# A change to a kernel

A Trainium2 kernel in Tile. Each change is traced through the code before it is run; then its result is given, and at the end why.

## The inputs

From the reference program:

~~~python
D_MODEL = 1024
BATCH = 1
SEQ = 512
DEPTH = 2
GRID_W = 64
CTX_LEN = 256
HEAD_DIM = 64
ATTN_DIM = D_MODEL // 2
N_Q_HEADS = ATTN_DIM // HEAD_DIM
N_KV_HEADS = N_Q_HEADS // 4
Q_PER_KV = N_Q_HEADS // N_KV_HEADS
KV_DIM = N_KV_HEADS * HEAD_DIM
GMLP_DIM = D_MODEL - ATTN_DIM
GMLP_GROUP_DIM = 128
N_GMLP_GROUPS = GMLP_DIM // GMLP_GROUP_DIM
CHUNK = 128
MIX_DIM = ATTN_DIM + GMLP_DIM
IN_DIM = ATTN_DIM + 2 * KV_DIM + 2 * GMLP_DIM
FF_DIM = 4 * D_MODEL
Q_BLOCK = 128
ROPE_THETA = 10000.0
EPS = 1e-6
N_MOD = 6
kernel_name = "hybrid_gmlp_gqa_prefix_dit"
_drawn_inputs = setup_inputs
def setup_inputs(seed: int = 0) -> dict:
    key = jax.random.key(seed)
    ks = jax.random.split(key, 17)
    f32 = jnp.float32
    nrm = lambda k, shape, s: (jax.random.normal(k, shape, f32) * s)
    gain = lambda k, shape: 1.0 + 0.02 * jax.random.normal(k, shape, f32)
    return {
        "x": nrm(ks[0], (BATCH, SEQ, D_MODEL), 1.0),
        "c": nrm(ks[1], (BATCH, D_MODEL), 1.0),
        "ctx": nrm(ks[2], (BATCH, CTX_LEN, D_MODEL), 1.0),
        "c_ctx": nrm(ks[3], (D_MODEL,), 1.0),
        "w_mod": nrm(ks[4], (DEPTH, D_MODEL, N_MOD * D_MODEL), D_MODEL ** -0.5),
        "b_mod": nrm(ks[5], (DEPTH, N_MOD * D_MODEL), 0.02),
        "norm1_g": gain(ks[6], (DEPTH, D_MODEL)),
        "w_in": nrm(ks[7], (DEPTH, D_MODEL, IN_DIM), D_MODEL ** -0.5),
        "q_norm_g": gain(ks[8], (DEPTH, HEAD_DIM)),
        "k_norm_g": gain(ks[9], (DEPTH, HEAD_DIM)),
        "gmlp_norm_g": gain(ks[10], (DEPTH, GMLP_DIM)),
        "w_spatial": nrm(ks[11], (DEPTH, N_GMLP_GROUPS, CHUNK, CHUNK), CHUNK ** -0.5),
        "b_spatial": gain(ks[12], (DEPTH, N_GMLP_GROUPS, CHUNK)),
        "w_out": nrm(ks[13], (DEPTH, MIX_DIM, D_MODEL), MIX_DIM ** -0.5),
        "norm2_g": gain(ks[14], (DEPTH, D_MODEL)),
        "w_ff1": nrm(ks[15], (DEPTH, D_MODEL, FF_DIM), D_MODEL ** -0.5),
        "w_ff2": nrm(ks[16], (DEPTH, FF_DIM, D_MODEL), FF_DIM ** -0.5),
    }
def setup_inputs(seed=0):
    import zlib
    import numpy as np
    out = dict(_drawn_inputs(seed))
    spreads = {}
    factors = {'ctx': 3.367,
     'norm1_g': 4.145,
     'q_norm_g': 8.0,
     'k_norm_g': 8.0,
     'gmlp_norm_g': 7.095,
     'b_spatial': 7.271,
     'norm2_g': 2.863}
    for name, (base, spread) in spreads.items():
        noise = np.random.default_rng([zlib.crc32(name.encode()), seed]).standard_normal(out[name].shape)
        drawn = base * np.exp(spread * noise) if base else spread * noise
        out[name] = __import__('jax').numpy.asarray(drawn.astype(out[name].dtype))
    for name, factor in factors.items():
        out[name] = (out[name] * factor).astype(out[name].dtype)
    return out
~~~

## The kernel

This version passes the check below. Parts that the changes do not touch are left out, as marked.

~~~python
from contextlib import ExitStack, nullcontext
import numpy as np
import concourse.bass as bass
import concourse.tile as tile
from concourse import mybir
from concourse._compat import with_exitstack
F32 = mybir.dt.float32
F32R = mybir.dt.float32r
I32 = mybir.dt.int32
AF = mybir.ActivationFunctionType
ALU = mybir.AluOpType
AX = mybir.AxisListType
D = 1024
KT = 8
SEQ = 512
CTX = 256
T = SEQ + CTX
DEPTH = 2
HD = 64
EPS = 1e-6
GELU_A = 0.044715
GELU_S = GELU_A * float(np.sqrt(2.0 / np.pi))
PK1 = {"c": (0, 8), "cc": (8, 16), "bmod": (16, 112), "ng": (112, 144), "gn": (144, 152), "ident": (152, 280), "sel": (280, 312)}
PK2 = {"qg": (0, 64), "kg": (64, 128), "bs": (128, 640)}
LATE = (3, None)
PAR = {"KF": 1, "XO": 1, "MS": 3, "KB": 6, "S0": 200.0, "S2": 1.0, "BK": 1, "CS": 0, "S1": 2400.0, "NS": 2, "CX": 0,
       "FM0": 'DA', "FM1": '', "FC": 7, "MP": [0, 1], "YC": [0, 1], "YK": [0], "RM": {}, "WP": ['out1', 'out0'],
       "QP": [1], "R1": [1], "R2": [1], "SK": [0], "VG": [], "VL": [0], "LP": {}, "SQ": 0, "CL": 0, "MQ": 0,
       "FG0": [[0, 1], [2, 3]], "FG1": [[0, 1], [2], [3]], "QK0": 10000.0, "QK1": 9300.0, "TURN0": 3600.0,
       "TURN1": 5800.0, "G0": 13600.0, "G1": 22100.0, "T0": 6600.0, "T1": 7000.0, "TC": 1000.0, "PV0": 3100.0,
       "PV1": 9800.0, "NC": 21600.0, "REL": 4100.0, "MV": 260.0, "NP": 14, "P0": 1600.0, "P1": 3400.0, "PC": 1300.0,
       "N001": 3500.0, "N010": 1800.0, "N011": 2000.0, "N101": 2600.0, "N110": 2000.0, "N111": 3900.0}
def once(fn):
    left = [fn]
    return lambda: left.pop()() if left else None
class Flow:
    def __init__(self):
        self.vt = 0.0
        self.todo = []
        self.n = 0
        self.fillers = []
        self.busy = False
    def defer(self, delay, fn):
        self.n += 1
        self.todo.append((self.vt + delay, self.n, fn))
        self.todo.sort(key=lambda e: e[:2])
    def tick(self, ns=0.0):
        self.vt += ns
        if self.busy:
            return
        self.busy = True
        while self.todo and self.todo[0][0] <= self.vt:
            self.todo.pop(0)[2]()
        self.busy = False
    def fill(self, until):
        while self.vt < until:
            if not self.fillers:
                nxt = min([until] + [e[0] for e in self.todo])
                self.vt = max(self.vt, nxt)
            else:
                try:
                    if next(self.fillers[0]) == "wait":
                        nxt = min([until] + [e[0] for e in self.todo])
                        self.vt = max(self.vt, nxt)
                except StopIteration:
                    self.fillers.pop(0)
            self.tick()
    def fill0(self, until):
        while self.vt < until:
            self.vt = max(self.vt, min([until] + [e[0] for e in self.todo]))
            self.tick()
    def step(self):
        while self.fillers:
            try:
                if next(self.fillers[0]) != "wait":
                    break
                return
            except StopIteration:
                self.fillers.pop(0)
        self.tick()
    def drain(self):
        while self.todo:
            self.fill(self.todo[0][0] + 1e-6)
    def run_fillers(self):
        while self.fillers:
            self.fill(self.vt + 1.0)
FILL0 = "mmoooooooomomom.mom.mom.mom.mo.oo"
EARLY = [f"A{i}" for i in range(7, 3, -1)] + [f"B{i}" for i in range(7)] + ["C0", "C1"] + [f"A{i}" for i in range(7, 3, -1)]
PLAN = (("w0", "w1", "x0", "kv", "A0", "u2", "A1", "A2", "x1", "B0", "B1", "B2"),
        ("u0", "u3", "A0", "A1", "kv", "u1", "u2", "B0", "B1"))
def block_order():
    o = []
    mod = lambda j: [("mod", 0, j, kb) for kb in range(0, 4, 1 if j < 4 else 2)]
    tok = lambda l, g: [("tok", l, g, kb) for kb in range(2)]
    for l in range(DEPTH):
        if l == 0:
            o += mod(0) + mod(2) + tok(0, 0)[:1] + mod(1) + mod(3) + [("ctx",)] * (not PAR["XO"]) + tok(0, 0)[1:] + [("ctx",)] * PAR["XO"]
        else:
            o += tok(l, 0)
        for s in PLAN[l]:
            if s[0] in "uw":
                o.append(("u", l, int(s[1])))
            elif s in ("A0", "B0"):
                o += tok(l, 3 if s == "A0" else 4)
        o += tok(l, 1) + tok(l, 2)
        if LATE[l] is not None:
            o.append(("u", l, LATE[l]))
        if l == 0:
            o += mod(4) + mod(5)
            rest = mod(6) + mod(7) + mod(8) + mod(9) + mod(10) + mod(11)
            n = 0
            for c in FILL0:
                if c == "m":
                    o.append(rest.pop(0))
                elif c == "o":
                    if n % 4 == 0:
                        o.append(("out", 0, 0, n // 4))
                    n += 1
            o += rest
        else:
            o += [("out", l, 0, nb) for nb in range(4)]
        o += [("out", l, 1, nb) for nb in range(4)]
        o += [("ff1", l, m) for m in range(4)]
        for ch in range(8):
            if ch < 7:
                o.append(("ff1", l, ch * 4 + 4))
            o += [("ff2", l, ch, nb) for nb in range(4)]
            if ch < 7:
                o += [("ff1", l, ch * 4 + 4 + i) for i in range(1, 4)]
    return o
@with_exitstack
def trunk(ctx: ExitStack, tc: tile.TileContext, xT, pk1, pk2, rope, wsT, w_mod, w_tok, w_u, w_out, w_ff1, w_ff2, outT):
    nc = tc.nc
    vec, act, pe, pool_e = nc.vector, nc.scalar, nc.tensor, nc.gpsimd
    fl = Flow()
    const = ctx.enter_context(tc.tile_pool(name="const", bufs=1))
    units = ctx.enter_context(tc.tile_pool(name="units", bufs=1))
    ring = ctx.enter_context(tc.tile_pool(name="ring", bufs=1))
    tmp = ctx.enter_context(tc.tile_pool(name="tmp", bufs=1))
    psum = ctx.enter_context(tc.tile_pool(name="psum", bufs=1, space=bass.MemoryType.PSUM))
    seq = [0]
    def nm(s):
        seq[0] += 1
        return f"{s}_{seq[0]}"
    def unit(tag, shape, dt=F32R):
        return units.tile(shape, dt, tag=tag, name=nm(tag))
    def tw(shape, dt=F32):
        return tmp.tile(shape, dt, tag="w", name=nm("w"), bufs=3)
    def tsm(shape, dt=F32):
        return tmp.tile(shape, dt, tag="s", name=nm("s"), bufs=3)
    def tk(shape, dt=F32R):
        return tmp.tile(shape, dt, tag="k", name=nm("k"), bufs=1)
    def small(n, dt=F32, tag="m", bufs=9):
        return tmp.tile([128, n], dt, tag=tag, name=nm(tag), bufs=bufs)
    def pa():
        return psum.tile([128, 1024], F32, tag="a", name=nm("pa"), bufs=2)
    def pb(shape=(128, 512)):
        return psum.tile(list(shape), F32, tag="b", name=nm("pb"), bufs=2)
    def pt(shape=(128, 512)):
        return psum.tile(list(shape), F32, tag="t", name=nm("pt"), bufs=2)
    def mm(out, a, b, start, stop, n):
        pe.matmul(out, a, b, start=start, stop=stop)
        fl.vt += max(n / 2.4, 113.0) + 3.0
    def split(hi, lo, src, eng=None):
        act.copy(hi, src)
        (eng or vec).tensor_tensor(out=lo, in0=src, in1=hi.bitcast(F32), op=ALU.subtract)
    order = block_order()
    dram = {"mod": w_mod, "tok": w_tok, "u": w_u, "out": w_out, "ff1": w_ff1, "ff2": w_ff2}
    state = {"pos": 0, "live": 0, "freed": 0}
    ready = []
    RING = 4
    held = []
    def convert():
        if held:
            split(*held.pop(0))
    def pump():
        while state["live"] < RING and state["pos"] < len(order):
            key = order[state["pos"]]
            if key == ("ctx",):
                for i in range(4):
                    nc.sync.dma_start(X[i][:, :, SEQ:T], xT[i][:, :, SEQ:T])
                state["pos"] += 1
                continue
            src = dram[key[0]]
            for i in key[1:]:
                src = src[i]
            early = EARLY[state["pos"]] if state["pos"] < len(EARLY) else None
            if early:
                raw = unit(early, [128, 1024], F32)
            elif key[0] == "mod":
                two = [ring.tile([128, 1024], F32, tag=t, name=nm(t), bufs=RING) for t in ("hi", "lo")]
                for i in range(2):
                    nc.sync.dma_start(two[i], w_mod[0, key[2], key[3] + i])
                ready.append((key, *two))
                state["pos"] += 1
                state["live"] += 1
                continue
            else:
                raw = ring.tile([128, 1024], F32, tag="raw", name=nm("raw"), bufs=2)
            nc.sync.dma_start(raw, src)
            if key[0] == "mod":
                ready.append((key, raw, None))
                state["pos"] += 1
                continue
            hi = ring.tile([128, 1024], F32R, tag="hi", name=nm("hi"), bufs=RING)
            lo = ring.tile([128, 1024], F32R, tag="lo", name=nm("lo"), bufs=RING)
            if held is None:
                split(hi, lo, raw, pool_e if "%s%d" % key[:2] in PAR["WP"] else vec)
            else:
                held.append((hi, lo, raw))
            ready.append((key, hi, lo))
            state["pos"] += 1
            state["live"] += 1
    def settle():
        state["live"] -= state["freed"]
        state["freed"] = 0
        pump()
    def take(*key):
        if not ready:
            settle()
        k, hi, lo = ready.pop(0)
        assert k == key, (k, key)
        return hi, lo
    def release(n=1):
        state["freed"] += n
        fl.defer(PAR["REL"], settle)
    def rsqrt(v, n, l=0):
        if l:
            y = small(n)
            pool_e.tensor_tensor(out=y, in0=v, in1=mhalf[:, 0:n], op=ALU.pow)
            return y
        yi = small(n, I32)
        vec.tensor_scalar(yi, v.bitcast(I32), -0.5, 1595932665.0, op0=ALU.mult, op1=ALU.add)
        y = yi.bitcast(F32)
        t, r = small(n), small(n)
        vec.tensor_tensor(out=t, in0=y, in1=y, op=ALU.mult)
        vec.scalar_tensor_tensor(out=t, in0=t, scalar=-0.703952253, in1=v, op0=ALU.mult, op1=ALU.mult)
        vec.scalar_tensor_tensor(out=y, in0=t, scalar=1.681914091, in1=y, op0=ALU.add, op1=ALU.mult)
        vec.tensor_tensor(out=t, in0=y, in1=y, op=ALU.mult)
        vec.tensor_tensor(out=r, in0=t, in1=v, op=ALU.mult)
        vec.tensor_scalar(t, r, 0.375, -1.25, op0=ALU.mult, op1=ALU.add)
        vec.tensor_tensor(out=t, in0=t, in1=r, op=ALU.mult)
        vec.scalar_tensor_tensor(out=y, in0=t, scalar=1.875, in1=y, op0=ALU.add, op1=ALU.mult)
        return y
    c1 = const.tile([128, 312], F32, name="c1")
    nc.sync.dma_start(c1, pk1)
    P1 = lambda k: c1[:, PK1[k][0]:PK1[k][1]]
    ident = P1("ident")
    ones = const.tile([128, 128], F32, name="ones")
    pool_e.memset(ones, 1.0)
    mhalf = const.tile([128, 8], F32, name="mhalf")
    pool_e.memset(mhalf, -0.5)
    X = [unit(f"X{i}", [128, 2, T], F32) for i in range(4)]
# ... lines 254 to 256 left out
    sc = const.tile([128, 8, 2], F32, name="silu")
    cin = c1[:, 0:16].rearrange("p (c k) -> p k c", c=2)
    act.activation(sc, cin, AF.Tanh, scale=0.5)
    vec.scalar_tensor_tensor(out=sc, in0=sc, scalar=1.0, in1=cin, op0=ALU.add, op1=ALU.mult)
    vec.tensor_scalar_mul(sc, sc, 0.5)
    S32 = const.tile([128, 8, 32], F32, name="S32")
    vec.tensor_copy(S32.rearrange("p k (r c) -> p k r c", c=2), sc.unsqueeze(2).broadcast_to([128, 8, 16, 2]))
    modT = [const.tile([128, 48, 2], F32, name=f"modT{l}") for l in range(DEPTH)]
    Amod = [[const.tile([128, 8, 2], F32, name=f"A{l}{w}") for w in range(2)] for l in range(DEPTH)]
    def mod_chunk(l, j, lag=1200.0):
        ps = pb()
        ns = PAR["NS"] if j < 4 else 4
        rows = ns * 32
        for kb in range(0, 4, ns // 2):
# ... lines 271 to 282 left out
        def fin():
            p4 = pt((128, 4, 2))
            for a in range(4):
                pe.matmul(p4[a * 32:a * 32 + 32], P1("sel")[0:rows], tr[0:rows].rearrange("p (m a i) -> p a m i", m=4, a=4)[:, a, :, 0:2], start=True, stop=True)
            mod_store(l, j, p4)
# ... lines 288 to 292 left out
    def mod_wide(l):
        raw = tk([128, 2, 512], F32)
        def load(i):
            j, k = divmod(i, KT)
            if j < 12:
                (nc.gpsimd if PAR["MQ"] else nc.sync).dma_start(raw[:, k % 2, :], w_mod[l, j, k // 2][:, (k % 2) * 512:(k % 2) * 512 + 512])
        load(0)
        for j in range(12):
# ... lines 301 to 332 left out
            if nc_ == 1:
                yield
    def mod_store(l, j, src, nc_=2):
        b0 = PK1["bmod"][0] + l * 48 + j * 4
        vec.tensor_tensor(out=modT[l][:, j * 4:j * 4 + 4, 0:nc_], in0=src, in1=c1[:, b0:b0 + 4].unsqueeze(2).broadcast_to([128, 4, nc_]), op=ALU.add)
        if j // 2 in (1, 4):
            w, k0 = (0 if j // 2 == 1 else 1), (j % 2) * 4
            g0 = PK1["ng"][0] + (l * 2 + w) * 8 + k0
            vec.scalar_tensor_tensor(out=Amod[l][w][:, k0:k0 + 4, 0:nc_], in0=modT[l][:, j * 4:j * 4 + 4, 0:nc_], scalar=1.0,
                                     in1=c1[:, g0:g0 + 4].unsqueeze(2).broadcast_to([128, 4, nc_]), op0=ALU.add, op1=ALU.mult)
    cx = kv0 = None
    ET = mybir.EngineType
    EN = {"D": ET.DVE, "P": ET.PE, "A": ET.Activation, "G": ET.Pool}
    def region(name):
        e = PAR["RM"].get(name, "")
        return tc.manual_schedule(engines={EN[c] for c in e}) if e else nullcontext()
    def run(gen):
        for _ in gen:
            fl.tick()
    class Norm:
        def __init__(self, l, w, off, n, cond):
            self.l, self.w, self.off, self.n, self.cond = l, w, off, n, cond
            self.acc = None
            self.tagn = 1 << (2 * l + w)
        def step(self, k):
            off, n = self.off, self.n
            if k == 0:
                tg = "acc0" if off == 0 else "acc1"
                self.acc = tmp.tile([128, n], F32, tag=tg, name=nm(tg), bufs=1)
                act.activation(self.acc, xk(0)[:, off:off + n], AF.Square)
                return
            sq = (tw if self is cx and PAR['SQ'] else tsm)([128, n])
            act.activation(sq, xk(k)[:, off:off + n], AF.Square)
            eng = pool_e if k < 7 and PAR["NP"] & self.tagn or self is cx else vec
            eng.tensor_tensor(out=self.acc, in0=self.acc, in1=sq, op=ALU.add)
# ... lines 368 to 382 left out
        def diag(self, r):
            nt = self.n // 128
            self.dg = tw([128, nt, 128])
            vec.tensor_copy(self.dg, r.unsqueeze(2).broadcast_to([128, nt, 128]))
        def bcast(self):
            self.bc = pt()
            for t in range(self.n // 128):
                pe.transpose(self.bc[:, t * 128:t * 128 + 128], self.dg[:, t, :], ident)
        def apply(self, h, ks=range(KT), between=None):
            l, w, off, n, cond = self.l, self.w, self.off, self.n, self.cond
            B = lambda k: modT[l][:, w * 24 + k, cond:cond + 1]
            def low(k, t):
                (pool_e if k % 2 < PAR['LP'].get('%d%d%d' % (l, w, off // 256), 0) else vec).scalar_tensor_tensor(out=h[k][:, 1, off:off + n], in0=t, scalar=B(k), in1=h[k][:, 0, off:off + n].bitcast(F32), op0=ALU.add, op1=ALU.subtract)
# ... lines 396 to 406 left out
        def finish_later(self, h, d1=None):
            def one():
                self.sums()
                fl.defer(d1 or PAR["N1%d%d" % (self.l, self.w)], two)
            def two():
                self.bcast()
                self.apply(h)
            fl.defer(PAR["N0%d%d" % (self.l, self.w)], one)
    class TokProj:
        def __init__(self, l, grp, h, npair, sink):
            self.h, self.npair, self.sink, self.left = h, npair, sink, npair
            self.key = ("tok", l, grp)
            self.wb = {}
            self.early = PAR["BK"] == 1 and kv0 is None
        def passes(self, k):
            if k // 4 not in self.wb:
                self.wb[k // 4] = take(*self.key, k // 4)
            hi, lo = self.wb[k // 4]
            c = slice((k % 4) * 256, (k % 4 + 1) * 256)
            hk = self.h[k]
            return lambda ts: ((hk[:, 0, ts], hi[:, c]), (hk[:, 0, ts], lo[:, c]), (hk[:, 1, ts], hi[:, c]))
        def bank(self, tp):
            ps = (pt if self.early else pb)((128, 2, 256))
            self.left -= 1
            for t in range(2):
                ts = slice((tp * 2 + t) * 128, (tp * 2 + t + 1) * 128)
                for k in range(KT):
                    for i, (a, b) in enumerate(self.passes(k)(ts)):
                        mm(ps[:, t, :], a, b, k == 0 and i == 0, k == KT - 1 and i == 2, 256)
                    if k % 4 == 3:
                        if self.left == 0 and t == 1:
                            release()
                        fl.tick()
            self.sink(tp, ps)
            fl.tick()
        def wide(self, ks=range(KT)):
            if 0 in ks:
                self.left -= 2
                self.ps = [pa().rearrange("p (t n) -> p t n", t=2) for _ in range(2)]
            for k in ks:
                for t in range(4):
                    ts = slice(t * 128, t * 128 + 128)
                    for i, (a, b) in enumerate(self.passes(k)(ts)):
                        mm(self.ps[t // 2][:, t % 2, 0:256], a, b, k == 0 and i == 0, k == KT - 1 and i == 2, 256)
                fl.tick()
            if KT - 1 in ks:
                for tp in range(2):
                    self.sink(tp, self.ps[tp][:, :, 0:256])
    DENSE = {0: ((0, 384), (384, 384)), 1: ((0, 512),)}
    def fm_mms(dst, pairs, off, n):
        tot, i = 3 * len(pairs), 0
        for whi, wlo, rhi, rlo in pairs:
            for a, b in ((whi, rhi), (whi, rlo), (wlo, rhi)):
                mm(dst, a, b[:, off:off + n], i == 0, i == tot - 1, n)
                i += 1
    def w8(wb, R):
        whi, wlo = wb
        return [(whi[:, k * 128:k * 128 + 128], wlo[:, k * 128:k * 128 + 128], R[k][:, 0, :], R[k][:, 1, :]) for k in range(KT)]
    def w4(wb, m, R):
        whi, wlo = wb
        o = (m % 2) * 128
        return [(whi[:, k * 256 + o:k * 256 + o + 128], wlo[:, k * 256 + o:k * 256 + o + 128], R[k][:, 0, :], R[k][:, 1, :]) for k in range(4)]
    def consts(l):
        k2 = const.tile([128, 640], F32, tag="k2", name=nm("k2"))
# ... lines 471 to 474 left out
        G = const.tile([128, 2, 2, 4, 64], F32, tag="G", name=nm("G"))
# ... lines 476 to 482 left out
        wr = ring.tile([128, 512], F32, tag="raw", name=nm("raw"), bufs=2)
        nc.sync.dma_start(wr, wsT[l])
        ws = const.tile([128, 2, 512], F32R, tag="ws", name=nm("ws"))
        split(ws[:, 0, :], ws[:, 1, :], wr)
        vec.tensor_scalar_mul(P2("bs"), P2("bs"), 0.5)
        gnh = const.tile([128, 4], F32, tag="gnh", name=nm("gnh"))
# ... lines 489 to 491 left out
    def layer(l, h, nxt, K, kv=None, kv0=0):
        last = l == DEPTH - 1
        TQ = SEQ if last else T
        NP = TQ // 256
        dense = DENSE[l]
        nd, dn = len(dense), dense[0][1]
        P2, G, ws, gnh = K
        kA = unit("B0", [128, 2, T])
        kB = unit("B1", [128, 2, T])
        V = unit("B2", [128, 6, 2, 128])
        Q = []
        def qk(ps4, tp, nh, which):
            sq = tsm([128, 2, nh, 64])
            act.activation(sq, ps4, AF.Square)
            ss = small(2 * nh)
            vec.tensor_reduce(out=ss.rearrange("p (a b) -> p a b", b=nh), in_=sq, axis=AX.X, op=ALU.add)
            t1 = tw([128, 2, nh, 64])
            if tp < 2:
                bcast = lambda a: a.unsqueeze(2).broadcast_to([128, 2, nh, a.shape[-1]])
                vec.tensor_tensor(out=t1, in0=ps4, in1=bcast(G[:, which, 0, tp * 2:tp * 2 + 2, :]), op=ALU.mult)
                t2 = tsm([128, 2, nh, 64])
                for hf in range(2):
                    o, i = slice(hf * 32, hf * 32 + 32), slice(32 - hf * 32, 64 - hf * 32)
                    vec.tensor_tensor(out=t2[:, :, :, o], in0=ps4[:, :, :, i], in1=bcast(G[:, which, 1, tp * 2:tp * 2 + 2, o]), op=ALU.mult)
                (pool_e if l in PAR['R1'] else vec).tensor_tensor(out=t1, in0=t1, in1=t2, op=ALU.add)
            else:
                g = P2(("qg", "kg")[which]).unsqueeze(1).unsqueeze(1).broadcast_to([128, 2, nh, 64])
                vec.tensor_tensor(out=t1, in0=ps4, in1=g, op=ALU.mult)
            vec.tensor_scalar(ss, ss, 1.0 / HD, EPS, op0=ALU.mult, op1=ALU.add)
            r = rsqrt(ss, 2 * nh, l)
            (pool_e if l in PAR['R2'] else vec).tensor_tensor(out=t1, in0=t1, in1=r.rearrange("p (a b) -> p a b", b=nh).unsqueeze(3).broadcast_to([128, 2, nh, 64]), op=ALU.mult)
            return t1
        def stack(t1, nh, which):
            stk = tk([128, 2, nh, 192 if which else 128])
            act.copy(stk[:, :, :, 0:64], t1)
            (pool_e if l in PAR['SK'] else vec).tensor_tensor(out=stk[:, :, :, 64:128], in0=t1, in1=stk[:, :, :, 0:64].bitcast(F32), op=ALU.subtract)
            if which:
                act.copy(stk[:, :, :, 128:192], t1)
            return stk
        def turn(stk, tp, plan):
            for dst, hs in plan:
                p = pt()
                for i, (hh, c0) in enumerate(hs):
                    for t in range(2):
                        o = i * 256 + t * 128
                        pe.transpose(p[:, o:o + 128], stk[:, t, hh, c0:c0 + 128].bitcast(F32), ident)
                act.copy(dst[:, :, tp * 256:tp * 256 + 256], p.rearrange("p (h t) -> p h t", h=2))
            fl.vt += 110.0 * 4 * len(plan)
        turns = []
        def turned(t1, nh, which, tp, plan):
            late = []
            @once
            def one():
                stk = stack(t1, nh, which)
                late.append(once(lambda: turn(stk, tp, plan)))
                fl.defer(PAR["TURN%d" % l], late[0])
            def all_of_it():
                one()
                late[0]()
            turns.append(all_of_it)
            fl.defer(PAR["QK%d" % l], one)
        def sink_kv(tp, ps):
            t1 = qk(ps[:, :, 0:128].rearrange("p t (h d) -> p t h d", d=64), tp, 2, 1)
            vps = ps[:, :, 128:256].rearrange("p t (h d) -> p t h d", d=64)
            vd = V[:, tp * 2:tp * 2 + 2]
            act.copy(vd[:, :, :, 0:64], vps)
            vec.tensor_tensor(out=vd[:, :, :, 64:128], in0=vps, in1=vd[:, :, :, 0:64].bitcast(F32), op=ALU.subtract)
            turned(t1, 2, 1, tp, [(kA, [(0, 0), (1, 0)]), (kB, [(0, 64), (1, 64)])])
        def sink_q(grp):
            def f(tp, ps):
                if tp == 0:
                    for f_ in mixes if grp else ():
                        f_()
                    if not grp:
                        for f_ in mixes[0:NP]:
                            f_()
                        for g in range(2):
                            split_gm(g, f"G{g}", pool_e)
                    Q.extend(unit(f"B{3 + grp * 2 + i}", [128, 2, T]) for i in range(2))
                t1 = qk(ps.rearrange("p t (h d) -> p t h d", d=64), tp, 4, 0)
                turned(t1, 4, 0, tp, [(Q[grp * 2 + i], [(2 * i, 0), (2 * i + 1, 0)]) for i in range(2)])
            return f
        if kv is None:
            kv = TokProj(l, 0, h, 3, None)
        kv.sink = sink_kv
        with region('kv%d' % l):
            kv.wide(range(kv0, KT))
        U = [unit(f"C{i}", [128, 2, T], F32) for i in range(2)]
        def gelu2(dst, src, shape):
            t = tsm(shape)
            act.activation(t, src, AF.Square)
            vec.scalar_tensor_tensor(out=t, in0=t, scalar=1.0 / GELU_A, in1=src, op0=ALU.add, op1=ALU.mult)
            act.activation(t, t, AF.Tanh, scale=GELU_S)
            if dst is None:
                dst = t
            vec.scalar_tensor_tensor(out=dst, in0=t, scalar=1.0, in1=src, op0=ALU.add, op1=ALU.mult)
            return dst
        upart = {}
        def u_part(m, part):
            off, n = ((0, SEQ), (SEQ, CTX))[part]
            if part == 0:
                upart[m] = take("u", l, m)
            ps = (pt if PAR["BK"] == 2 and m and not part else pb)()[:, 0:n]
            fm_mms(ps, w8(upart[m], h), off, n)
            if part:
                release()
            fl.tick()
            gelu2(U[m // 2][:, m % 2, off:off + n], ps, [128, n])
        def u_tile(m):
            wb = take("u", l, m)
            ps = pb() if nd == 1 and m < 2 else pa()
            for i, (off, n) in enumerate(dense):
                fm_mms(ps[:, i * 512:i * 512 + n], w8(wb, h), off, n)
                if i == nd - 1:
                    release()
                fl.tick()
                u, src = U[m // 2][:, m % 2, off:off + n], ps[:, i * 512:i * 512 + n]
                if m == LATE[l]:
                    v = gelu2(None, src, [128, n])
                    pool_e.tensor_tensor(out=u, in0=v, in1=u, op=ALU.mult)
                else:
                    gelu2(u, src, [128, n])
        mixes = []
        def sink_g(gp):
            def f(tp, ps):
                v = gelu2(None, ps.rearrange("p t n -> p (t n)"), [128, 512])
                st = small(24, tag="bn", bufs=2).rearrange("p (a b) -> p a b", b=6)
                mv = small(8, tag="mv", bufs=2).rearrange("p (a b) -> p a b", b=2)
                for i in range(4):
                    vec.bn_stats(out=st[:, i, :], in_=v[:, i * 128:i * 128 + 128])
                    vec.bn_aggr(out=mv[:, i, :], in_=st[:, i, :])
                ve = small(4)
                vec.tensor_scalar(ve, mv[:, :, 1], 4 * EPS, None, op0=ALU.add)
                r = rsqrt(ve, 4, l)
                for i in range(4):
                    (pool_e if l in PAR['VG'] else vec).tensor_scalar(v[:, i * 128:i * 128 + 128], v[:, i * 128:i * 128 + 128], mv[:, i, 0:1], r[:, i:i + 1], op0=ALU.subtract, op1=ALU.mult)
                if len(mixes) > 1:
                    mixes[-2]()
                vg = unit(("B5", "B6")[len(mixes) % 2], [128, 2, 512])
                split(vg[:, 0, :], vg[:, 1, :], v, pool_e if l in PAR['VL'] else vec)
                @once
                def mixing():
                    mx = pt((128, 2, 256))
                    for g in range(2):
                        for t in range(2):
                            c = slice(t * 256 + g * 128, t * 256 + g * 128 + 128)
                            w = slice((gp * 2 + g) * 128, (gp * 2 + g) * 128 + 128)
                            for i, (a, b) in enumerate(((0, 0), (0, 1), (1, 0))):
                                mm(mx[:, g, t * 128:t * 128 + 128], vg[:, a, c], ws[:, b, w], i == 0, i == 2, 128)
                    u = U[gp][:, :, tp * 256:tp * 256 + 256]
                    e = tsm([128, 2, 256])
                    for g in range(2):
                        G_ = gp * 2 + g
                        to = u if G_ == LATE[l] else e
                        vec.scalar_tensor_tensor(out=to[:, g, :].rearrange("p (t q) -> p t q", t=2), in0=mx[:, g, :].rearrange("p (t q) -> p t q", t=2),
                                                 scalar=gnh[:, G_:G_ + 1], in1=P2("bs")[:, G_ * 128:G_ * 128 + 128].unsqueeze(1).broadcast_to([128, 2, 128]),
                                                 op0=ALU.mult, op1=ALU.add)
                    gs = [g for g in range(2) if gp * 2 + g != LATE[l]]
                    gs = slice(gs[0], gs[-1] + 1)
                    pool_e.tensor_tensor(out=u[:, gs], in0=e[:, gs], in1=u[:, gs], op=ALU.mult)
                mixes.append(mixing)
                fl.defer(PAR["G%d" % l], mixing)
            return f
        GM = []
        def split_gm(g, home, eng):
            gm = unit(home, [128, 2, T])
            src = U[g // 2][:, g % 2, 0:TQ]
            act.copy(gm[:, 0, 0:TQ], src)
            eng.tensor_tensor(out=gm[:, 1, 0:TQ], in0=src, in1=gm[:, 0, 0:TQ].bitcast(F32), op=ALU.subtract)
            GM.append(gm)
        with region('proj%d' % l):
            gproj = {}
            for s in PLAN[l]:
                if s[0] == "u":
                    u_tile(int(s[1]))
                elif s[0] in "wx":
                    u_part(int(s[1]), "wx".index(s[0]))
                elif s == "kv":
                    kv.bank(2)
                else:
                    gp = "AB".index(s[0])
                    if s[1] == "0":
                        gproj[gp] = TokProj(l, 3 + gp, h, NP, sink_g(gp))
                    gproj[gp].bank(int(s[1]))
        with region('q%d' % l):
            for g in range(2):
                qp = TokProj(l, 1 + g, h, NP, sink_q(g))
                for tp in range(NP):
                    qp.bank(tp)
            if LATE[l] is not None:
                u_tile(LATE[l])
        def make_gm():
            for g in range(2, 4):
                split_gm(g, f"A{g}", pool_e if g > 2 or l == 0 else vec)
        def gate(i, m, off, n, src):
            for a, b, cond in ((0, SEQ, 0), (SEQ, T, 1)):
                s, e = max(a, off), min(b, off + n)
                if s < e:
                    xs = xk(m)[:, s:e]
                    vec.scalar_tensor_tensor(out=xs, in0=src[:, s - off:e - off], scalar=modT[l][:, i * 8 + m, cond:cond + 1], in1=xs, op0=ALU.mult, op1=ALU.add)
        def proj4(keys, R, i, passes, bank, post=None, gates=None):
            wbs = {}
            for pi, parts in enumerate(passes):
# ... lines 695 to 714 left out
        def attn_tile(j, blk, hh, qt, st):
# ... lines 716 to 751 left out
            def third():
                if hh == 0:
                    st["mix"] = tmp.tile([128, 256], F32, tag="mix", name=nm("mix"), bufs=1)
# ... lines 755 to 766 left out
                t = tmp.tile([64, 256], F32, tag="pv", name=nm("pv"), bufs=1)
                act.copy(t, o[64:128, 0:256])
                vec.tensor_tensor(out=mix[hh * 64:hh * 64 + 64, :], in0=o[0:64, 0:256], in1=t, op=ALU.add)
                if hh == 1:
                    vec.tensor_tensor(out=mix, in0=o[:, 256:512], in1=mix, op=ALU.mult)
                    b = slice(blk * 256, blk * 256 + 256)
                    split(Q[j][:, 0, b], Q[j][:, 1, b], mix, pool_e if l in PAR['QP'] else vec)
                    done[ctxq] += 1
            fl.defer(PAR["T%d" % l] if not ctxq else PAR["TC"], second)
        def attention(blks, period):
            goal = fl.vt
            for j in range(4):
                for f in turns[0:3 + NP * (1 + j // 2)]:
                    f()
                for blk in blks:
                    st = {}
                    for hh in range(2):
                        for qt in range(2):
                            attn_tile(j, blk, hh, qt, st)
                            fl.tick()
                            if last:
                                goal += period
                                fl.fill(goal)
                            else:
                                goal = max(goal, fl.vt) + period
                                fl.step()
                                fl.fill0(goal)
        def gm_out():
            make_gm()
            yield from proj4(("out", l, 0), GM, 2, [dense], "b")
        def mods(js):
            for j in js:
                yield from mod_chunk(0, j)
        def mixed(a, b):
            for c in FILL0:
                if c == ".":
                    yield "wait"
                else:
                    next(a if c == "o" else b)
                    yield
            yield from a
            yield from b
# ... lines 809 to 815 left out
        h2, held = [], []
        def finish2(nr):
            if not h2:
                h2.extend(unit(f"A{k}", [128, 2, T]) for k in range(8))
            nr.finish_later(h2)
        def outpost(m, off):
            nr = n2[off]
            nr.step(m)
            if m == 7:
                if done[0] == 8:
                    finish2(nr)
                else:
                    held.append(nr)
        fl.fillers = [gm_out(), proj4(("out", l, 1), Q, 2, [[p[0:2]] for p in order2], "b", outpost, gates)]
# ... lines 830 to 841 left out
        H = {}
        def relu2(m, src, off, n):
            hd = H[m]
            r = tw([128] + list(src.shape[1:]))
            act.activation(r, src, AF.Relu)
            hi = hd[:, 0, off:off + n]
            lo = hd[:, 1, off:off + n]
            if len(src.shape) == 3:
                hi, lo = (a.rearrange("p (a b) -> p a b", a=src.shape[1]) for a in (hi, lo))
            act.activation(hi, r, AF.Square)
            vec.tensor_tensor(out=r, in0=r, in1=r, op=ALU.mult)
            vec.tensor_tensor(out=lo, in0=r, in1=hi.bitcast(F32), op=ALU.subtract)
# ... lines 854 to 893 left out
        def more(n=1):
            for _ in range(n):
                if wide is not None:
                    next(wide, None)
        def steady(chs):
            for ch in chs:
# ... lines 900 to 902 left out
                R = [H.pop(ch * 4 + kk) for kk in range(4)]
# ... lines 904 to 911 left out
                    def post(m, off):
                        nr = n1[off]
                        nr.step(m)
                        if m == 7:
                            if not nxt:
                                nxt.extend(unit(f"A{k}", [128, 2, T]) for k in range(8))
                            nr.finish_later(nxt, None if off == 0 else PAR["NC"])
# ... lines 919 to 926 left out
        ET = mybir.EngineType
        eng = {"": (), "D": {ET.DVE}, "PD": {ET.PE, ET.DVE}, "P": {ET.PE}, "DQ": {ET.DVE, ET.Pool}, "DA": {ET.DVE, ET.Activation}, "DAG": {ET.DVE, ET.Activation, ET.Pool}, "A": {ET.Activation}, "AG": {ET.Activation, ET.Pool}, "DG": {ET.DVE, ET.Pool}, "G": {ET.Pool}, "PDA":{ET.PE, ET.DVE, ET.Activation}}[PAR["FM%d" % l]]
# ... lines 929 to 972 left out
    ET = mybir.EngineType
    MSS = {1: {ET.PE}, 2: {ET.PE, ET.Activation}, 3: {ET.PE, ET.DVE}, 4: {ET.PE, ET.DVE, ET.Activation}}
# ... lines 975 to 981 left out
    held = None
# ... lines 983 to 987 left out
_ORDER = ["xT", "pk1", "pk2", "rope", "wsT", "w_mod", "w_tok", "w_u", "w_out", "w_ff1", "w_ff2"]
def _layout(x, c, ctx, c_ctx, w_mod, b_mod, norm1_g, w_in, q_norm_g, k_norm_g, gmlp_norm_g, w_spatial, b_spatial,
            w_out, norm2_g, w_ff1, w_ff2):
    A = lambda a: np.asarray(a)
    C = np.ascontiguousarray
    f = np.float32
    L = DEPTH
# ... lines 995 to 999 left out
    o["pk1"] = C(np.concatenate([col(A(c)[0]), col(c_ctx), col(b_mod), col(ng), col(gmlp_norm_g), np.eye(128, dtype=f), np.tile(np.eye(32, dtype=f), (4, 1))], axis=1))
# ... lines 1001 to 1004 left out
    cl = np.tile(np.arange(64, dtype=f), SEQ // 64)
    inv = (10000.0 ** (-np.arange(16, dtype=f) / 16)).astype(f)
    ang = np.stack([r[:, None] * inv, cl[:, None] * inv], axis=1).astype(f).reshape(4, 128, 32)
    o["rope"] = C(np.stack([np.cos(ang), np.sin(ang)]).astype(f).transpose(2, 0, 1, 3))
    o["wsT"] = C(A(w_spatial).transpose(0, 3, 1, 2).reshape(L, 128, 512))
    o["w_mod"] = C(A(w_mod).reshape(L, 4, 2, 128, 12, 512).transpose(0, 4, 1, 3, 2, 5).reshape(L, 12, 4, 128, 1024))
    w = A(w_in)
    wq = w[:, :, 0:512].reshape(L, D, 8, 64)[..., perm].reshape(L, D, 512)
    wk = w[:, :, 512:640].reshape(L, D, 2, 64)[..., perm].reshape(L, D, 128)
    wt = np.concatenate([wk, w[:, :, 640:768], wq, w[:, :, 1280:1792]], axis=2)
    o["w_tok"] = C(wt.reshape(L, 2, 4, 128, 5, 256).transpose(0, 4, 1, 3, 2, 5).reshape(L, 5, 2, 128, 1024))
    o["w_u"] = C(w[:, :, 768:1280].reshape(L, 8, 128, 4, 128).transpose(0, 3, 2, 1, 4).reshape(L, 4, 128, 1024))
    wo = A(w_out).reshape(L, 2, 4, 128, 4, 256).transpose(0, 1, 4, 3, 2, 5).reshape(L, 2, 4, 128, 1024)
    o["w_out"] = C(wo[:, ::-1])
    o["w_ff1"] = C(A(w_ff1).reshape(L, 8, 128, 32, 128).transpose(0, 3, 2, 1, 4).reshape(L, 32, 128, 1024))
    o["w_ff2"] = C(A(w_ff2).reshape(L, 8, 4, 128, 4, 256).transpose(0, 1, 4, 3, 2, 5).reshape(L, 8, 4, 128, 1024))
    return o
def kernel(**inputs):
    import concourse.bacc as _bacc
# ... lines 1024 to 1027 left out
    for name in _ORDER:
        a = lay[name]
        arrays[f"in_{name}"] = a
        args.append(nc.dram_tensor(f"in_{name}", a.shape, mybir.dt.from_np(a.dtype), kind="ExternalInput").ap())
    out = nc.dram_tensor("out_T", (8, 128, SEQ), F32, kind="ExternalOutput").ap()
# ... lines 1033 to 1038 left out
~~~

## The check

Each version is built for the chip and then run in the instruction-level simulator with its race detector on. The run must end, and the outputs must be finite and agree with the reference within bounds. A version can fail by a data race, a semaphore race, a deadlock, NaN or inf, wrong values, a read of memory that it has not written, or a refusal by the build. The simulator fills memory that was never written with NaN and refuses most reads of bytes that still belong to an earlier tile. Tile gives a tile its slot at its first write; tiles of one tag take their slots in the order in which the code first writes them, while other ready work may be reordered; a deadlock over slots is found when the kernel is built.

## Change 1, to the kernel above

~~~diff
--- before.py
+++ after.py
@@ -28,7 +28,7 @@
        "QP": [1], "R1": [1], "R2": [1], "SK": [0], "VG": [], "VL": [0], "LP": {}, "SQ": 0, "CL": 0, "MQ": 0,
        "FG0": [[0, 1], [2, 3]], "FG1": [[0, 1], [2], [3]], "QK0": 10000.0, "QK1": 9300.0, "TURN0": 3600.0,
        "TURN1": 5800.0, "G0": 13600.0, "G1": 22100.0, "T0": 6600.0, "T1": 7000.0, "TC": 1000.0, "PV0": 3100.0,
-       "PV1": 9800.0, "NC": 21600.0, "REL": 4100.0, "MV": 260.0, "NP": 14, "P0": 1600.0, "P1": 3400.0, "PC": 1300.0,
+       "PV1": 9800.0, "NC": 12000.0, "REL": 4100.0, "MV": 260.0, "NP": 14, "P0": 1600.0, "P1": 3400.0, "PC": 1300.0,
        "N001": 3500.0, "N010": 1800.0, "N011": 2000.0, "N101": 2600.0, "N110": 2000.0, "N111": 3900.0}
 def once(fn):
     left = [fn]
@@ -86,12 +86,12 @@
             self.fill(self.vt + 1.0)
 FILL0 = "mmoooooooomomom.mom.mom.mom.mo.oo"
 EARLY = [f"A{i}" for i in range(7, 3, -1)] + [f"B{i}" for i in range(7)] + ["C0", "C1"] + [f"A{i}" for i in range(7, 3, -1)]
-PLAN = (("w0", "w1", "x0", "kv", "A0", "u2", "A1", "A2", "x1", "B0", "B1", "B2"),
-        ("u0", "u3", "A0", "A1", "kv", "u1", "u2", "B0", "B1"))
+PLAN = (("w0", "w1", "x0", "kv", "x1", "G0", "u2", "G1", "G2"),
+        ("u0", "u3", "u1", "kv", "G0", "u2", "G1"))
 def block_order():
     o = []
     mod = lambda j: [("mod", 0, j, kb) for kb in range(0, 4, 1 if j < 4 else 2)]
-    tok = lambda l, g: [("tok", l, g, kb) for kb in range(2)]
+    tok = lambda l, g: [("tok", l, b) for b in ((0, 1), (2, 3, 4, 5), (6, 7, 8, 9))[g]]
     for l in range(DEPTH):
         if l == 0:
             o += mod(0) + mod(2) + tok(0, 0)[:1] + mod(1) + mod(3) + [("ctx",)] * (not PAR["XO"]) + tok(0, 0)[1:] + [("ctx",)] * PAR["XO"]
@@ -100,9 +100,9 @@
         for s in PLAN[l]:
             if s[0] in "uw":
                 o.append(("u", l, int(s[1])))
-            elif s in ("A0", "B0"):
-                o += tok(l, 3 if s == "A0" else 4)
-        o += tok(l, 1) + tok(l, 2)
+            elif s == "G0":
+                o += tok(l, 2)
+        o += tok(l, 1)
         if LATE[l] is not None:
             o.append(("u", l, LATE[l]))
         if l == 0:
@@ -168,13 +168,13 @@
     dram = {"mod": w_mod, "tok": w_tok, "u": w_u, "out": w_out, "ff1": w_ff1, "ff2": w_ff2}
     state = {"pos": 0, "live": 0, "freed": 0}
     ready = []
-    RING = 4
+    RING = 5
     held = []
     def convert():
         if held:
             split(*held.pop(0))
     def pump():
-        while state["live"] < RING and state["pos"] < len(order):
+        while state["live"] < (RING if held is None else 4) and state["pos"] < len(order):
             key = order[state["pos"]]
             if key == ("ctx",):
                 for i in range(4):
@@ -415,7 +415,7 @@
     class TokProj:
         def __init__(self, l, grp, h, npair, sink):
             self.h, self.npair, self.sink, self.left = h, npair, sink, npair
-            self.key = ("tok", l, grp)
+            self.key = ("tok", l)
             self.wb = {}
             self.early = PAR["BK"] == 1 and kv0 is None
         def passes(self, k):
@@ -452,6 +452,28 @@
             if KT - 1 in ks:
                 for tp in range(2):
                     self.sink(tp, self.ps[tp][:, :, 0:256])
+    class TokWide:
+        def __init__(self, l, b0, h, npair, sink):
+            self.l, self.b0, self.h, self.npair, self.sink = l, b0, h, npair, sink
+            self.wb = []
+        def bank(self, tp):
+            ps = pa().rearrange("p (t n) -> p t n", t=2)
+            for kb in range(4):
+                if tp == 0:
+                    self.wb.append(take("tok", self.l, self.b0 + kb))
+                hi, lo = self.wb[kb]
+                for t in range(2):
+                    ts = slice((tp * 2 + t) * 128, (tp * 2 + t + 1) * 128)
+                    for k2 in range(2):
+                        k = kb * 2 + k2
+                        hk, c = self.h[k], slice(k2 * 512, k2 * 512 + 512)
+                        for i, (a, b) in enumerate(((hk[:, 0, ts], hi[:, c]), (hk[:, 0, ts], lo[:, c]), (hk[:, 1, ts], hi[:, c]))):
+                            mm(ps[:, t, :], a, b, k == 0 and i == 0, k == KT - 1 and i == 2, 512)
+                    if t and tp == self.npair - 1:
+                        release()
+                    fl.tick()
+            self.sink(tp, ps)
+            fl.tick()
     DENSE = {0: ((0, 384), (384, 384)), 1: ((0, 512),)}
     def fm_mms(dst, pairs, off, n):
         tot, i = 3 * len(pairs), 0
@@ -538,7 +560,7 @@
                 act.copy(dst[:, :, tp * 256:tp * 256 + 256], p.rearrange("p (h t) -> p h t", h=2))
             fl.vt += 110.0 * 4 * len(plan)
         turns = []
-        def turned(t1, nh, which, tp, plan):
+        def turned(t1, nh, which, tp, plan, need=0):
             late = []
             @once
             def one():
@@ -548,7 +570,7 @@
             def all_of_it():
                 one()
                 late[0]()
-            turns.append(all_of_it)
+            turns.append((need, all_of_it))
             fl.defer(PAR["QK%d" % l], one)
         def sink_kv(tp, ps):
             t1 = qk(ps[:, :, 0:128].rearrange("p t (h d) -> p t h d", d=64), tp, 2, 1)
@@ -557,20 +579,14 @@
             act.copy(vd[:, :, :, 0:64], vps)
             vec.tensor_tensor(out=vd[:, :, :, 64:128], in0=vps, in1=vd[:, :, :, 0:64].bitcast(F32), op=ALU.subtract)
             turned(t1, 2, 1, tp, [(kA, [(0, 0), (1, 0)]), (kB, [(0, 64), (1, 64)])])
-        def sink_q(grp):
-            def f(tp, ps):
-                if tp == 0:
-                    for f_ in mixes if grp else ():
-                        f_()
-                    if not grp:
-                        for f_ in mixes[0:NP]:
-                            f_()
-                        for g in range(2):
-                            split_gm(g, f"G{g}", pool_e)
-                    Q.extend(unit(f"B{3 + grp * 2 + i}", [128, 2, T]) for i in range(2))
-                t1 = qk(ps.rearrange("p t (h d) -> p t h d", d=64), tp, 4, 0)
-                turned(t1, 4, 0, tp, [(Q[grp * 2 + i], [(2 * i, 0), (2 * i + 1, 0)]) for i in range(2)])
-            return f
+        def sink_q(tp, ps):
+            if tp == 0:
+                for f_ in mixes:
+                    f_()
+                Q.extend(unit(f"B{3 + i}", [128, 2, T]) for i in range(4))
+            for grp in range(2):
+                t1 = qk(ps[:, :, grp * 256:grp * 256 + 256].rearrange("p t (h d) -> p t h d", d=64), tp, 4, 0)
+                turned(t1, 4, 0, tp, [(Q[grp * 2 + i], [(2 * i, 0), (2 * i + 1, 0)]) for i in range(2)], grp)
         if kv is None:
             kv = TokProj(l, 0, h, 3, None)
         kv.sink = sink_kv
@@ -612,9 +628,9 @@
                 else:
                     gelu2(u, src, [128, n])
         mixes = []
-        def sink_g(gp):
-            def f(tp, ps):
-                v = gelu2(None, ps.rearrange("p t n -> p (t n)"), [128, 512])
+        def sink_g(gp, tp, v):
+            if True:
+                v = v.rearrange("p t n -> p (t n)")
                 st = small(24, tag="bn", bufs=2).rearrange("p (a b) -> p a b", b=6)
                 mv = small(8, tag="mv", bufs=2).rearrange("p (a b) -> p a b", b=2)
                 for i in range(4):
@@ -625,9 +641,9 @@
                 r = rsqrt(ve, 4, l)
                 for i in range(4):
                     (pool_e if l in PAR['VG'] else vec).tensor_scalar(v[:, i * 128:i * 128 + 128], v[:, i * 128:i * 128 + 128], mv[:, i, 0:1], r[:, i:i + 1], op0=ALU.subtract, op1=ALU.mult)
-                if len(mixes) > 1:
-                    mixes[-2]()
-                vg = unit(("B5", "B6")[len(mixes) % 2], [128, 2, 512])
+                if len(mixes) > 3:
+                    mixes[-4]()
+                vg = unit(f"B{3 + len(mixes) % 4}", [128, 2, 512])
                 split(vg[:, 0, :], vg[:, 1, :], v, pool_e if l in PAR['VL'] else vec)
                 @once
                 def mixing():
@@ -651,16 +667,12 @@
                     pool_e.tensor_tensor(out=u[:, gs], in0=e[:, gs], in1=u[:, gs], op=ALU.mult)
                 mixes.append(mixing)
                 fl.defer(PAR["G%d" % l], mixing)
-            return f
-        GM = []
-        def split_gm(g, home, eng):
-            gm = unit(home, [128, 2, T])
-            src = U[g // 2][:, g % 2, 0:TQ]
-            act.copy(gm[:, 0, 0:TQ], src)
-            eng.tensor_tensor(out=gm[:, 1, 0:TQ], in0=src, in1=gm[:, 0, 0:TQ].bitcast(F32), op=ALU.subtract)
-            GM.append(gm)
+        def sink_gates(tp, ps):
+            vs = [gelu2(None, ps[:, :, gp * 256:gp * 256 + 256], [128, 2, 256]) for gp in range(2)]
+            for gp in range(2):
+                sink_g(gp, tp, vs[gp])
         with region('proj%d' % l):
-            gproj = {}
+            gproj = TokWide(l, 6, h, NP, sink_gates)
             for s in PLAN[l]:
                 if s[0] == "u":
                     u_tile(int(s[1]))
@@ -669,20 +681,21 @@
                 elif s == "kv":
                     kv.bank(2)
                 else:
-                    gp = "AB".index(s[0])
-                    if s[1] == "0":
-                        gproj[gp] = TokProj(l, 3 + gp, h, NP, sink_g(gp))
-                    gproj[gp].bank(int(s[1]))
+                    gproj.bank(int(s[1]))
         with region('q%d' % l):
-            for g in range(2):
-                qp = TokProj(l, 1 + g, h, NP, sink_q(g))
-                for tp in range(NP):
-                    qp.bank(tp)
+            qp = TokWide(l, 2, h, NP, sink_q)
+            for tp in range(NP):
+                qp.bank(tp)
             if LATE[l] is not None:
                 u_tile(LATE[l])
+        GM = []
         def make_gm():
-            for g in range(2, 4):
-                split_gm(g, f"A{g}", pool_e if g > 2 or l == 0 else vec)
+            for g in range(4):
+                gm = unit(f"A{g}", [128, 2, T])
+                src = U[g // 2][:, g % 2, 0:TQ]
+                act.copy(gm[:, 0, 0:TQ], src)
+                (pool_e if g > 1 else vec).tensor_tensor(out=gm[:, 1, 0:TQ], in0=src, in1=gm[:, 0, 0:TQ].bitcast(F32), op=ALU.subtract)
+                GM.append(gm)
         def gate(i, m, off, n, src):
             for a, b, cond in ((0, SEQ, 0), (SEQ, T, 1)):
                 s, e = max(a, off), min(b, off + n)
@@ -776,8 +789,9 @@
         def attention(blks, period):
             goal = fl.vt
             for j in range(4):
-                for f in turns[0:3 + NP * (1 + j // 2)]:
-                    f()
+                for need, f in turns:
+                    if need <= j // 2:
+                        f()
                 for blk in blks:
                     st = {}
                     for hh in range(2):
@@ -1012,7 +1026,8 @@
     wq = w[:, :, 0:512].reshape(L, D, 8, 64)[..., perm].reshape(L, D, 512)
     wk = w[:, :, 512:640].reshape(L, D, 2, 64)[..., perm].reshape(L, D, 128)
     wt = np.concatenate([wk, w[:, :, 640:768], wq, w[:, :, 1280:1792]], axis=2)
-    o["w_tok"] = C(wt.reshape(L, 2, 4, 128, 5, 256).transpose(0, 4, 1, 3, 2, 5).reshape(L, 5, 2, 128, 1024))
+    rows2 = lambda a, n: a.reshape(L, D // 128 // n, n, 128, a.shape[-1]).transpose(0, 1, 3, 2, 4).reshape(L, D // 128 // n, 128, 1024)
+    o["w_tok"] = C(np.concatenate([rows2(wt[:, :, 0:256], 4), rows2(wt[:, :, 256:768], 2), rows2(wt[:, :, 768:1280], 2)], axis=1))
     o["w_u"] = C(w[:, :, 768:1280].reshape(L, 8, 128, 4, 128).transpose(0, 3, 2, 1, 4).reshape(L, 4, 128, 1024))
     wo = A(w_out).reshape(L, 2, 4, 128, 4, 256).transpose(0, 1, 4, 3, 2, 5).reshape(L, 2, 4, 128, 1024)
     o["w_out"] = C(wo[:, ::-1])
~~~

### Trace

1. Hunks in order.
   - `PAR["NC"]` 21600 → 12000: delay of a norm callback.
   - `PLAN`: one `G` stream replaces `A` and `B`; `x1` moves ahead of it; layer 1 order changes.
   - `block_order`: `tok` becomes ten numbered blocks, 0-1, 2-5, 6-9.
   - `RING` 4 → 5 (tags `hi`, `lo`), capped at 4 while `held` is a list.
   - `TokProj.key` shortened; new `TokWide` on PSUM tag `a`, 512 columns per matmul.
   - `turned` gets `need`; `turns` holds pairs; `sink_q` makes two `t1` per bank.
   - `sink_g` takes `v` ready made; `vg` rotates over B3..B6; `sink_gates` makes two `v`.
   - `split_gm` and tags G0, G1 go; `make_gm` uses A0..A3.
   - `attention` filters on `need`; `_layout` repacks `w_tok`.

2. Weight layout. `rows2(a, n)` yields 8/n blocks of [128, n, cols]. For n=4, cols=256 that is 2 blocks; for n=2, cols=512 it is 4 blocks twice. Total 10, each 1024 wide. `TokWide` reads block `b0 + kb`, `slice(k2 * 512, ...)`, k = kb*2+k2, which matches. `TokProj` asks ("tok", l, k//4), columns (k%4)*256, which matches blocks 0 and 1. The values agree.

3. Ring. Could `take` run dry? Layer 0: kv blocks 0,1 and u0,u1 are live (4). x0 releases u0, kv.bank(2) releases two, x1 releases u1. G0 takes 6..9, then u2 makes 5, and RING is 5. At G2, `release()` runs at t=1 after the last matmul of that kb. Q takes 2..5, then u3 makes five. Layer 1: kv two plus u0, u3, u1 in turn, then 6..9 plus u2 = 5. `take` calls `settle` when `ready` is empty, so freed counts are collected. Order matches `block_order`. During the `held` phase the cap is 4, so the raw pattern there is the old one. Closed.

4. Space. `hi` and `lo` grow by one 4 KiB slot each, +8 KiB. G0 and G1 at 2*768*4 = 6 KiB each go in the printed code, −12 KiB. Whether ff1 uses those tags is in omitted lines. On the printed lines the total falls.

5. PSUM. `pa()` is 1024 fp32, two banks; `ps[:, t, :]` is 512 fp32, one bank exactly. Each t has its own start at k=0, i=0. The Trainium skill (PSUM) says a first matmul clears the written bits of its 2 KiB bank; t=0 and t=1 are in different banks, so neither erases the other. In `gelu2`, the vector operation has one PSUM input (`src`) and one SBUF input (`t`). The skill allows at most one from PSUM. Legal.

6. `sink_gates` slots: tag `s` has 3. `vs` holds v0 and v1. At layer 0, tp=2, `len(mixes)` is 4, so `mixes[-4]()` emits mixing 0, whose `e` takes the third. The next forced mixing allocates `e` after v0's `split` was emitted, so v0's slot is available. Tag B3 is reused only after mixing 0 was emitted, with its reads. Closed.

7. Does mixing of gp=1 precede u2? Layer 0: deferral 13600 after G0's sink; u2 costs 2*24*163 = 7824, and three kv turns add at most 2640. The mixing fires later, in G1. Layer 1: 22100 against u2 (5192) and G1 (10384); u2 is complete well before. Closed.

8. `make_gm` writes A0..A3 after every read of `h` by Q and u_tile is emitted. `h2` takes A0..A7 after `gm_out` is exhausted. Closed.

9. `stack` uses `tk`, `bufs=1`. Two `one` calls now fire on one tick (groups 0 and 1 of one tp). That makes stk_a, then stk_b, with the turns later. stk_b's first write waits for the transposes of turn a, which come later in the code but depend on nothing of stk_b. `kv.wide` already emits two at once in that way. The turns follow in the same order, so this pair alone has no cycle. The question is whether a forced turn can jump over a pending one: `attention` forces only `need <= j // 2`.

10. Layer 0. Ones of tp0 fire at T0+10384 = T1. Their turns fall in bank tp2, adding 1760. Ones of tp1 fire at about T1+10846; their turns are due at T1+14446. The tp2 sink is at T1+12144; u3's first tick is at T1+16056, so both tp1 turns are emitted. At j=0 only tp2's ones are open: group 0 is forced, and no older stack is pending. Closed.

11. Layer 1: NP=2, QK1=9300, TURN1=5800, and LATE[1] is None, so no u_tile follows. Sink tp0 at T0. Bank tp1 ticks every 6*216.33 = 1298: tick 7 is 9086, tick 8 is 10384. Both ones fire at tick 8: stk_a (group 0), stk_b (group 1). Their turns are due at T0+10384+5800. The tp1 sink comes at T0+10384. No mixing adds time: all ran through `mixes` in the tp0 sink.

12. At j=0 in `attention`, `turns` in list order gives: kv turns (done); (0, tp0), `one` spent, `late[0]()` emits turn a; (1, tp0) skipped since need 1 > 0; (0, tp1): `one()` writes stk_c, then `late[0]()` emits turn c. stk_b's turn is not yet emitted; it comes on a tick 5800 later, or at j=2.

13. Is that only reordering? stk_c's first write needs the single `k` slot, held by stk_b until turn b's transposes. Turn b's transposes write `p = pt()`, tag `t`, created after turn c's `p` in code order. Tiles of one tag are first written in that order, so turn b's `p` waits for turn c's `p`. Turn c's `p` is written by transposes of stk_c. The chain closes: stk_c → stk_b released → turn b's `p` → turn c's `p` → stk_c. The old code had `turns[0:3+NP*(1+j//2)]` with all group 0 entries ahead of group 1, so no forced turn skipped an older stack.

14. Can unseen lines rescue it? The lines between the q region and `attention` are partly left out. Only work advancing `vt` by 5800 or a drain there would emit turn b first. The printed lines around them (`h2`, `outpost`, `fl.fillers`) are set up for attention to consume the fillers, and show no such advance.

15. Remaining: tag `w` holds two `t1` of three, and tp0's are consumed before tp1's sink. `NC` at 12000 moves the callback earlier; its deciding lines are left out. No printed race appears.

16. Forecast: the layer 1 cycle between tag `k` (one slot) and tag `t` is met when the build allocates slots. It outranks the open points of space and `NC`. A deadlock found at build is expected.

Verdict before the run: it deadlocks (chance of passing: 27 in 100).

### Result

The version deadlocked.

~~~text
DeadlockException: Deadlock detected!
Tile k_1695_9845 (needed by I-9846, InstTensorCopy from kernel.py::548) is waiting for a slot of tag 'k' of pool 'tmp' (bufs=1); all of that tag's slots are held by k_1682_9802.
Tile pa_1728_9970 (needed by I-9971, InstMatmult from kernel.py::162) is waiting for a slot of tag 'a' of pool 'psum' (bufs=2); all of that tag's slots are held by pa_1709_9900, pa_1718_9940.
Tile w_1711_9907 (needed by I-9909, InstActivation from kernel.py::743) is waiting for a slot of tag 'w' of pool 'tmp' (bufs=3); all of that tag's slots are held by w_1685_9809, w_1690_9823, w_1700_9867.
Tile hi_1803_10263 (needed by I-10265, InstTensorCopy from kernel.py::165) is waiting for a slot of tag 'hi' of pool 'ring' (bufs=5); all of that tag's slots are held by hi_1673_9771, hi_1676_9777, hi_1679_9795, hi_1735_9999, hi_1767_10124.
Tile raw_2086_11458 (needed by I-11459, InstDMACopy from kernel.py::200) is waiting for a slot of tag 'raw' of pool 'ring' (bufs=2); all of that tag's slots are held by raw_1802_10261, raw_1834_10390.
If the tiles on a line above must be live at the same time, raise bufs= for their tag or give some of them another tag.
  line 1048, in kernel: with tile.TileContext(nc) as tc:
~~~

## Trying a fix

Steps 11 to 13 found it. `k_1682_9802` is layer 1's group 1, tp 0 stack; `k_1695_9845`, at line 548, is the group 0, tp 1 stack that `need <= j // 2` forces over it. Pending turns must be emitted first; doing so in `all_of_it` keeps the filter.

~~~diff
--- before.py
+++ after.py
@@ -561,4 +561,5 @@
             fl.vt += 110.0 * 4 * len(plan)
         turns = []
+        stacked = []
         def turned(t1, nh, which, tp, plan, need=0):
             late = []
@@ -567,6 +568,9 @@
                 stk = stack(t1, nh, which)
                 late.append(once(lambda: turn(stk, tp, plan)))
+                stacked.append(late[0])
                 fl.defer(PAR["TURN%d" % l], late[0])
             def all_of_it():
+                for f_ in stacked:
+                    f_()
                 one()
                 late[0]()
~~~

The open group 1 turn is now emitted before the forced tp 1 stack, so the single `k` slot and tag `t` follow one order. `once` makes the later deferred call harmless, and no buffer grows. Group 1 of tp 1 stays deferred and holds one of three `w` slots, leaving two for attention. The risk is a second fault in left-out lines, such as the norm callback that `NC` moves; a pass is more likely than not. Chance of passing: 75 in 100.

The patched version passed the check.

The pass confirms that emitting open turns before the forced stack removes the deadlock and that no second fault was behind it in the check; the patched version was not run on a chip. It cures the fault and keeps the `need` filter. It gives up part of the deferral: the loop over `stacked` also runs when attention calls a spent entry again, so a pending turn may come sooner than the slot requires.

## Why change 1 failed

By the stated slot rule, tiles of one tag are first written in code order, and in a one-slot tag the next tile waits for the last reader of the tile before it. That reader may come later in the code, as step 9 shows, so long as it does not itself wait on the next tile. Here turn b does, through the order of tag `t`.

On a chip. The build stops while the instructions are being ordered, so no program exists and nothing reaches a chip.

The trace in hindsight. The trace's forecast was right, and steps 11 to 13 decided it. Their ticks recount: eight of 6*216.33 = 1298 give 10384, the first past 9300, with the turns due 5800 later. Step 10's 10846, 12144 and 16056 hold too. Step 6 slips once: by step 7's count mixing 0 fires on a tick in G1, so at tp=2 `mixes[-4]()` is already spent and emits nothing; the step's conclusion stands. Step 11 slips in saying that all mixings of layer 1 ran in the tp0 sink: those of G0 are due 22100 after its sink, which falls in Q's first bank, since u2 and G1 take 15576 and that bank 10384 more. All have still run by the end of the tp0 sink, so its ticks for bank tp1 stand.

Step 14 rested on left-out lines, and the deadlock bears it out. The tag `t` edge in step 13 stays likely, because the message has no line for that tag. The patched version's pass settles the open doubts on space and `NC` for the check, since the patch changes neither.

To carry over. When a change regroups deferred work that shares a tag with fewer slots than the work has tiles, list the order in which tiles are written and the order in which their last readers are emitted. A filter that skips one pending reader and forces a later writer can close a slot cycle.
